# A change to a kernel

A Trainium2 kernel in Tile. Each change is traced through the code before it is run; then its result is given, and at the end why.

## The inputs

From the reference program:

~~~python
D_MODEL = 2048
BATCH = 1
SEQ = 256
DEPTH = 2
N_A_LAYERS = DEPTH // 2
N_B_LAYERS = DEPTH - N_A_LAYERS
CHUNK = 128
A_WIDTH = D_MODEL
A_GROUPS = 8
A_GROUP_DIM = A_WIDTH // A_GROUPS
HEAD_DIM = 64
N_Q_HEADS = D_MODEL // HEAD_DIM
N_KV_HEADS = 4
Q_PER_KV = N_Q_HEADS // N_KV_HEADS
WINDOW = 128
ROPE_THETA = 10000.0
D_FF = 4 * D_MODEL
LN_EPS = 1e-5
DEEPNORM_ALPHA = (2.0 * DEPTH) ** 0.25
DEEPNORM_BETA = (8.0 * DEPTH) ** -0.25
kernel_name = "yoco_sgu_swa_sink_deepnorm_trunk"
_drawn_inputs = setup_inputs
def setup_inputs(seed: int = 0) -> dict:
    key = jax.random.key(seed)
    ks = jax.random.split(key, 20)
    f32 = jnp.float32
    def nrm(k, shape, scale):
        return jax.random.normal(k, shape, f32) * scale
    x = jax.random.normal(ks[0], (BATCH, SEQ, D_MODEL), f32)
    a_w_in = nrm(ks[1], (N_A_LAYERS, D_MODEL, 2 * A_WIDTH), D_MODEL ** -0.5)
    a_b_in = nrm(ks[2], (N_A_LAYERS, 2 * A_WIDTH), 0.02)
    a_ln_v_g = 1.0 + nrm(ks[3], (N_A_LAYERS, A_WIDTH), 0.02)
    a_ln_v_b = nrm(ks[4], (N_A_LAYERS, A_WIDTH), 0.02)
    a_w_s = nrm(ks[5], (N_A_LAYERS, A_GROUPS, CHUNK, CHUNK), CHUNK ** -0.5)
    a_b_s = 1.0 + nrm(ks[6], (N_A_LAYERS, A_GROUPS, CHUNK), 0.1)
    a_w_out = nrm(ks[7], (N_A_LAYERS, A_WIDTH, D_MODEL), DEEPNORM_BETA * A_WIDTH ** -0.5)
    w_k = nrm(ks[8], (D_MODEL, N_KV_HEADS * HEAD_DIM), D_MODEL ** -0.5)
    w_v = nrm(ks[9], (D_MODEL, N_KV_HEADS * HEAD_DIM), DEEPNORM_BETA * D_MODEL ** -0.5)
    kv_w = jnp.concatenate([w_k, w_v], axis=-1)
    kv_b = nrm(ks[10], (2 * N_KV_HEADS * HEAD_DIM,), 0.02)
    b_w_q = nrm(ks[11], (N_B_LAYERS, D_MODEL, N_Q_HEADS * HEAD_DIM), D_MODEL ** -0.5)
    b_b_q = nrm(ks[12], (N_B_LAYERS, N_Q_HEADS * HEAD_DIM), 0.02)
    b_sinks = nrm(ks[13], (N_B_LAYERS, N_Q_HEADS), 1.0)
    b_w_o = nrm(ks[14], (N_B_LAYERS, N_Q_HEADS * HEAD_DIM, D_MODEL),
                DEEPNORM_BETA * (N_Q_HEADS * HEAD_DIM) ** -0.5)
    mlp_w_up = nrm(ks[15], (DEPTH, D_MODEL, D_FF), DEEPNORM_BETA * D_MODEL ** -0.5)
    mlp_w_down = nrm(ks[16], (DEPTH, D_FF, D_MODEL), DEEPNORM_BETA * D_FF ** -0.5)
    ln_g = 1.0 + nrm(ks[17], (DEPTH, 2, D_MODEL), 0.02)
    ln_b = nrm(ks[18], (DEPTH, 2, D_MODEL), 0.02)
    return {"x": x, "a_w_in": a_w_in, "a_b_in": a_b_in, "a_ln_v_g": a_ln_v_g,
            "a_ln_v_b": a_ln_v_b, "a_w_s": a_w_s, "a_b_s": a_b_s, "a_w_out": a_w_out,
            "kv_w": kv_w, "kv_b": kv_b, "b_w_q": b_w_q, "b_b_q": b_b_q,
            "b_sinks": b_sinks, "b_w_o": b_w_o, "mlp_w_up": mlp_w_up,
            "mlp_w_down": mlp_w_down, "ln_g": ln_g, "ln_b": ln_b}
def setup_inputs(seed=0):
    import zlib
    import numpy as np
    out = dict(_drawn_inputs(seed))
    spreads = {}
    factors = {'a_b_in': 8.0,
     'a_ln_v_g': 31.234,
     'a_ln_v_b': 31.882,
     'kv_b': 7.821,
     'b_b_q': 64.0,
     'b_sinks': 8.0,
     'a_b_s': 3.63,
     'b_w_q': 2.919}
    for name, (base, spread) in spreads.items():
        noise = np.random.default_rng([zlib.crc32(name.encode()), seed]).standard_normal(out[name].shape)
        drawn = base * np.exp(spread * noise) if base else spread * noise
        out[name] = __import__('jax').numpy.asarray(drawn.astype(out[name].dtype))
    for name, factor in factors.items():
        out[name] = (out[name] * factor).astype(out[name].dtype)
    return out
~~~

## The kernel

This version passes the check below.

~~~python
from contextlib import ExitStack
import numpy as np
import concourse.bass as bass
import concourse.tile as tile
from concourse import mybir
from concourse._compat import with_exitstack
from concourse.masks import make_identity
F32 = mybir.dt.float32
F32R = mybir.dt.float32r
AF = mybir.ActivationFunctionType
ALU = mybir.AluOpType
AX = mybir.AxisListType
P = 128
S = 256
NT = S // P
D = 2048
NK = D // P
DFF = 4 * D
NFC = DFF // D
HD = 64
NQH = D // HD
NKV = 4
QPK = NQH // NKV
NG = 8
ALPHA = 4.0 ** 0.25
EPS = 1e-5
NEG = -3.0e38
TILE = 1024
RAW_AHEAD = 3
SPLIT_AHEAD = 3
class Weights:
    def __init__(self, nc, pool, tiles):
        self.nc, self.pool, self.tiles = nc, pool, tiles
        self.raw, self.parts = {}, {}
        self.n_raw = self.n_split = self.n_used = 0
    def ahead(self, n_raw, n_split):
        nc = self.nc
        while self.n_split < min(n_split, len(self.tiles)):
            self._load(self.n_split + 1)
            raw = self.raw.pop(self.n_split)
            hi = self.pool.tile([P, TILE], F32R, tag="w_hi", bufs=SPLIT_AHEAD + 1, name="w_hi")
            lo = self.pool.tile([P, TILE], F32R, tag="w_lo", bufs=SPLIT_AHEAD + 1, name="w_lo")
            nc.scalar.copy(out=hi, in_=raw)
            nc.vector.tensor_tensor(out=lo, in0=raw, in1=hi.bitcast(F32), op=ALU.subtract)
            self.parts[self.n_split] = (hi, lo)
            self.n_split += 1
        self._load(n_raw)
    def _load(self, n):
        while self.n_raw < min(n, len(self.tiles)):
            raw = self.pool.tile([P, TILE], F32, tag="w_raw", bufs=RAW_AHEAD + 1, name="w_raw")
            self.nc.sync.dma_start(out=raw, in_=self.tiles[self.n_raw])
            self.raw[self.n_raw] = raw
            self.n_raw += 1
    def get(self):
        n = self.n_used
        self.n_used += 1
        self.ahead(n + 1 + RAW_AHEAD, n + 1 + SPLIT_AHEAD)
        return self.parts.pop(n)
@with_exitstack
def trunk(ctx: ExitStack, tc: tile.TileContext, t, out):
    nc = tc.nc
    const = ctx.enter_context(tc.tile_pool(name="const", bufs=1))
    wpool = ctx.enter_context(tc.tile_pool(name="wpool", bufs=1))
    big = ctx.enter_context(tc.tile_pool(name="big", bufs=1))
    bc = ctx.enter_context(tc.tile_pool(name="bc", bufs=2))
    work = ctx.enter_context(tc.tile_pool(name="work", bufs=2))
    small = ctx.enter_context(tc.tile_pool(name="small", bufs=2))
    psum = ctx.enter_context(tc.tile_pool(name="psum", bufs=2, space=bass.MemoryType.PSUM))
    def tiles_of(name):
        w = t[name]
        return [w[i] for i in range(w.shape[0])]
    weights = Weights(nc, wpool, [
        x for name in ("win_v", "win_u", "wout", "up0", "down0", "kv", "wq", "wo", "up1", "down1")
        for x in ([] if name.startswith("down") else
                  mlp_order(tiles_of(name), tiles_of("down" + name[2:])) if name.startswith("up") else
                  tiles_of(name))
    ])
    ident = const.tile([P, P], F32, name="ident")
    make_identity(nc, ident)
    half = const.tile([P, 1], F32, name="half")
    nc.gpsimd.memset(half, -0.5)
    def load_const(name, shape, eng=None):
        c = const.tile(shape, F32, name=f"c_{name}")
        (eng or nc.gpsimd).dma_start(out=c, in_=t[name])
        return c
    def load_wide(name):
        c = bc.tile([P, D], F32, tag="wide", name=f"b_{name}")
        nc.gpsimd.dma_start(out=c, in_=t[name].partition_broadcast(P))
        return c
    def split(dst_hi, dst_lo, src):
        nc.scalar.copy(out=dst_hi, in_=src)
        nc.vector.tensor_tensor(out=dst_lo, in0=src, in1=dst_hi.bitcast(F32), op=ALU.subtract)
    def rows_product(stat, fillers=None):
        ps = psum.tile([P, NT, 512], F32, tag="mm", name="ps_r")
        for i in range(NK // 2):
            hi, lo = weights.get()
            for j in range(2):
                k = 2 * i + j
                wh, wl = hi[:, j * 512:(j + 1) * 512], lo[:, j * 512:(j + 1) * 512]
                for tok in range(NT):
                    xh = stat[:, k, tok * P:(tok + 1) * P]
                    xl = stat[:, k, S + tok * P:S + (tok + 1) * P]
                    first, last = k == 0, k == NK - 1
                    nc.tensor.matmul(out=ps[:, tok, :], lhsT=xh, rhs=wh, start=first, stop=False)
                    nc.tensor.matmul(out=ps[:, tok, :], lhsT=xh, rhs=wl, start=False, stop=False)
                    nc.tensor.matmul(out=ps[:, tok, :], lhsT=xl, rhs=wh, start=False, stop=last)
            if fillers is not None:
                fillers(i)
        return ps
    def cols_product(stat, fillers=None):
        ps = psum.tile([P, 2, 2 * S], F32, tag="mm", name="ps_c")
        for i in range(NK // 4):
            hi, lo = weights.get()
            for j in range(4):
                k = 4 * i + j
                for b in range(2):
                    w = slice(j * 256 + b * P, j * 256 + (b + 1) * P)
                    first, last = k == 0, k == NK - 1
                    def high():
                        nc.tensor.matmul(out=ps[:, b, :], lhsT=hi[:, w], rhs=stat[:, k, :],
                                         start=first, stop=last)
                    def low():
                        nc.tensor.matmul(out=ps[:, b, 0:S], lhsT=lo[:, w], rhs=stat[:, k, 0:S],
                                         start=False, stop=False)
                    if last:
                        low()
                        high()
                    else:
                        high()
                        low()
            if fillers is not None:
                fillers(i)
        return ps
    def gather_halves(ps, bias=None):
        part = work.tile([P, 2, S], F32, tag="part", name="part")
        if bias is None:
            nc.scalar.copy(out=part, in_=ps[:, :, S:])
        else:
            for b in range(2):
                nc.scalar.activation(out=part[:, b, :], in_=ps[:, b, S:], func=AF.Identity,
                                     bias=bias[:, b:b + 1])
        full = work.tile([P, 2, S], F32, tag="full", name="full")
        nc.vector.tensor_tensor(out=full, in0=ps[:, :, 0:S], in1=part, op=ALU.add)
        return full
    def stats_tile():
        return small.tile([P, NT, 4, 6], F32, tag="stats", name="stats")
    def moments(stats, tok):
        mv = small.tile([P, 2], F32, tag="mv", bufs=4, name="mv")
        nc.vector.bn_aggr(out=mv, in_=stats[:, tok])
        ve = small.tile([P, 1], F32, tag="ve", bufs=4, name="ve")
        nc.vector.tensor_scalar(out=ve, in0=mv[:, 1:2], scalar1=EPS, scalar2=None, op0=ALU.add)
        rstd = small.tile([P, 1], F32, tag="rstd", bufs=4, name="rstd")
        nc.gpsimd.tensor_tensor(out=rstd, in0=ve, in1=half, op=ALU.pow)
        return mv[:, 0:1], rstd
    def norm_transposed(acc, stats, g, b, xT):
        ms = [moments(stats, tok) for tok in range(NT)]
        for q in range(4):
            pt = psum.tile([P, 4, S], F32, tag="aux", name="pt")
            for tok in range(NT):
                mu, rstd = ms[tok]
                a = acc[:, tok, q * 512:(q + 1) * 512]
                nc.vector.tensor_scalar(out=a, in0=a, scalar1=mu, scalar2=rstd,
                                        op0=ALU.subtract, op1=ALU.mult)
                for k in range(4):
                    nc.tensor.transpose(out=pt[:, k, tok * P:(tok + 1) * P],
                                        in_=a[:, k * P:(k + 1) * P], identity=ident)
            for h in range(2):
                f = work.tile([P, 2, S], F32, tag="full", name="f")
                for k in range(2):
                    kk = 4 * q + 2 * h + k
                    nc.vector.tensor_scalar(out=f[:, k, :], in0=pt[:, 2 * h + k, :],
                                            scalar1=g[:, kk:kk + 1], scalar2=b[:, kk:kk + 1],
                                            op0=ALU.mult, op1=ALU.add)
                kk = slice(4 * q + 2 * h, 4 * q + 2 * h + 2)
                split(xT[:, kk, 0:S], xT[:, kk, S:], f)
    def norm_rows(x, g, b):
        for q in range(4):
            s = slice(q * 512, (q + 1) * 512)
            wide = [P, NT, 512]
            nc.vector.tensor_tensor(out=x[:, :, s], in0=x[:, :, s],
                                    in1=g[:, s].unsqueeze(1).to_broadcast(wide), op=ALU.mult)
            nc.vector.tensor_tensor(out=x[:, :, s], in0=x[:, :, s],
                                    in1=b[:, s].unsqueeze(1).to_broadcast(wide), op=ALU.add)
    def residual(acc, ps, n, stats, scale):
        s = slice(n * 512, (n + 1) * 512)
        for tok in range(NT):
            nc.vector.scalar_tensor_tensor(out=acc[:, tok, s], in0=acc[:, tok, s], scalar=scale,
                                           in1=ps[:, tok, :], op0=ALU.mult, op1=ALU.add)
            if stats is not None:
                nc.vector.bn_stats(out=stats[:, tok, n, :], in_=acc[:, tok, s])
    def mlp(x, xT, g0, b0):
        stats = stats_tile()
        for fc in range(NFC):
            hT = big.tile([P, NK, 2 * S], F32R, tag="hT", name="hT")
            for c in range(NK // 2):
                ps = cols_product(xT)
                full = gather_halves(ps)
                nc.vector.scalar_tensor_tensor(out=full, in0=full, scalar=0.0, in1=full,
                                               op0=ALU.max, op1=ALU.mult)
                split(hT[:, 2 * c:2 * c + 2, 0:S], hT[:, 2 * c:2 * c + 2, S:], full)
                if fc == 0 and c == 1:
                    norm_rows(x, g0, b0)
            for n in range(4):
                ps = rows_product(hT)
                residual(x, ps, n, stats if fc == NFC - 1 else None, ALPHA if fc == 0 else 1.0)
        return stats
    x = big.tile([P, NT, D], F32, tag="xa", name="x")
    xT = big.tile([P, NK, 2 * S], F32R, tag="xT", name="xT")
    ln_c = load_const("ln_c", [P, 6, NK])
    with tc.tile_pool(name="gating", bufs=1) as gp:
        raw = gp.tile([P, NK, S], F32, tag="uT", name="raw")
        for q in range(8):
            s = slice(2 * q, 2 * q + 2)
            (nc.scalar if q % 2 else nc.gpsimd).dma_start(out=raw[:, s, :], in_=t["xT"][:, s, :])
            if q == 0:
                weights.ahead(2, 1)
            split(xT[:, s, 0:S], xT[:, s, S:], raw[:, s, :])
        bv = []
        for n in range(4):
            bv.append(gp.tile([P, 512], F32, tag="bv", bufs=2, name="bv"))
            nc.gpsimd.dma_start(out=bv[n], in_=t["b_in_v"][:, n * 512:(n + 1) * 512].partition_broadcast(P))
        lnv_g = load_wide("lnv_g")
        lnv_b = load_wide("lnv_b")
        bu = gp.tile([P, NK], F32, name="bu")
        nc.gpsimd.dma_start(out=bu, in_=t["b_in_u"])
        bs = gp.tile([P, NG * P], F32, name="bs")
        nc.gpsimd.dma_start(out=bs, in_=t["b_s"].partition_broadcast(P))
        wsT = gp.tile([P, NG, P], F32, name="wsT")
        nc.gpsimd.dma_start(out=wsT, in_=t["w_sT"])
        nc.gpsimd.affine_select(out=wsT, in_=wsT, compare_op=ALU.is_ge, fill=0.0, base=0,
                                pattern=[[0, NG], [1, P]], channel_multiplier=-1)
        nc.gpsimd.dma_start(out=x, in_=t["x"].rearrange("(b p) d -> p b d", p=P))
        v = gp.tile([P, NT, D], F32, name="v")
        vstats = stats_tile()
        for n in range(4):
            ps = rows_product(xT)
            s = slice(n * 512, (n + 1) * 512)
            for tok in range(NT):
                tmp = work.tile([P, 512], F32, tag="part", name="tmp")
                nc.vector.tensor_tensor(out=tmp, in0=ps[:, tok, :], in1=bv[n], op=ALU.add)
                nc.scalar.activation(out=v[:, tok, s], in_=tmp, func=AF.Gelu)
                nc.vector.bn_stats(out=vstats[:, tok, n, :], in_=v[:, tok, s])
        def norm_v():
            for tok in range(NT):
                mu, rstd = moments(vstats, tok)
                for q in range(4):
                    s = slice(q * 512, (q + 1) * 512)
                    nc.vector.scalar_tensor_tensor(out=v[:, tok, s], in0=v[:, tok, s], scalar=mu,
                                                   in1=lnv_g[:, s], op0=ALU.subtract, op1=ALU.mult)
                    nc.vector.scalar_tensor_tensor(out=v[:, tok, s], in0=v[:, tok, s], scalar=rstd,
                                                   in1=lnv_b[:, s], op0=ALU.mult, op1=ALU.add)
        uT = gp.tile([P, NK, S], F32, tag="uT", name="uT")
        yT = big.tile([P, NK, 2 * S], F32R, tag="hT", name="yT")
        def gate(g):
            ps = psum.tile([P, 2, NT, P], F32, tag="aux", name="ps_g")
            for b in range(2):
                for c in range(NT):
                    d = (2 * g + b) * P
                    nc.tensor.matmul(out=ps[:, b, c, :], lhsT=v[:, c, d:d + P], rhs=wsT[:, g, :],
                                     start=True, stop=True)
            sg = work.tile([P, 2 * NT, P], F32, tag="part", name="sg")
            nc.vector.tensor_tensor(
                out=sg, in0=ps.rearrange("p b c i -> p (b c) i"),
                in1=bs[:, g * P:(g + 1) * P].unsqueeze(1).to_broadcast([P, 2 * NT, P]), op=ALU.add)
            y = work.tile([P, 2, S], F32, tag="full", name="y")
            nc.vector.tensor_tensor(out=y, in0=sg.rearrange("p (b c) i -> p b (c i)", b=2),
                                    in1=uT[:, 2 * g:2 * g + 2, :], op=ALU.mult)
            split(yT[:, 2 * g:2 * g + 2, 0:S], yT[:, 2 * g:2 * g + 2, S:], y)
        for c in range(NK // 2):
            ps = cols_product(xT)
            full = gather_halves(ps)
            for b in range(2):
                kk = 2 * c + b
                nc.scalar.activation(out=uT[:, kk, :], in_=full[:, b, :], func=AF.Gelu,
                                     bias=bu[:, kk:kk + 1])
            if c == 0:
                norm_v()
            if c >= 2:
                gate(c - 2)
        gate(6)
        gate(7)
    stats = stats_tile()
    g0, b0 = load_wide("ln_g00"), load_wide("ln_b00")
    for n in range(4):
        residual(x, rows_product(yT), n, stats, ALPHA)
    xT = big.tile([P, NK, 2 * S], F32R, tag="xT", name="xT1")
    norm_transposed(x, stats, ln_c[:, 0], ln_c[:, 1], xT)
    stats = mlp(x, xT, g0, b0)
    g0, b0 = load_wide("ln_g01"), load_wide("ln_b01")
    xT = big.tile([P, NK, 2 * S], F32R, tag="xT", name="xT2")
    norm_transposed(x, stats, ln_c[:, 2], ln_c[:, 3], xT)
    with tc.tile_pool(name="attn", bufs=2) as attn:
        cos = attn.tile([P, S], F32, bufs=1, name="cos")
        nc.gpsimd.dma_start(out=cos, in_=t["cos"])
        sin = attn.tile([P, S], F32, bufs=1, name="sin")
        nc.gpsimd.dma_start(out=sin, in_=t["sin"])
        bk = attn.tile([P, 2], F32, bufs=1, name="bk")
        nc.gpsimd.dma_start(out=bk, in_=t["b_k"])
        bq = attn.tile([P, NK], F32, bufs=1, name="bq")
        nc.gpsimd.dma_start(out=bq, in_=t["b_q"])
        bvv = attn.tile([P, NKV * HD], F32, bufs=1, name="bvv")
        nc.gpsimd.dma_start(out=bvv, in_=t["b_v"].partition_broadcast(P))
        sink = attn.tile([P, NQH], F32, bufs=1, name="sink")
        nc.gpsimd.dma_start(out=sink, in_=t["sinks"].partition_broadcast(P))
        mask = attn.tile([P, 2 * P], F32, bufs=1, name="mask")
        nc.gpsimd.memset(mask, 0.0)
        nc.gpsimd.affine_select(out=mask, in_=mask, compare_op=ALU.is_gt, fill=NEG, base=0,
                                pattern=[[1, 2 * P]], channel_multiplier=-1)
        nc.gpsimd.affine_select(out=mask, in_=mask, compare_op=ALU.is_ge, fill=NEG, base=P,
                                pattern=[[-1, 2 * P]], channel_multiplier=1)
        def rope(ps, bias, out_, scale):
            full = gather_halves(ps, bias)
            swap = attn.tile([P, 2, S], F32, tag="swap", name="swap")
            for q in range(4):
                src, dst = slice((q ^ 1) * 32, (q ^ 1) * 32 + 32), slice(q * 32, q * 32 + 32)
                if q % 2:
                    nc.scalar.copy(out=swap[dst], in_=full[src])
                else:
                    nc.vector.tensor_copy(out=swap[dst], in_=full[src])
            both = [P, 2, S]
            for a, table in ((full, cos), (swap, sin)):
                nc.vector.scalar_tensor_tensor(out=a, in0=a, scalar=scale,
                                               in1=table.unsqueeze(1).to_broadcast(both),
                                               op0=ALU.mult, op1=ALU.mult)
            nc.vector.tensor_tensor(out=out_, in0=full, in1=swap, op=ALU.add)
        kr = attn.tile([P, 2, S], F32, bufs=1, name="kr")
        rope(cols_product(xT), bk, kr, 1.0)
        kT = attn.tile([P, NKV, S], F32, bufs=1, name="kT")
        for g in range(NKV):
            src = kr[(g % 2) * HD:(g % 2 + 1) * HD, g // 2, :]
            nc.vector.tensor_copy(out=kT[0:HD, g, :], in_=src)
            nc.scalar.copy(out=kT[HD:P, g, :], in_=src)
        ps = psum.tile([P, NT, 512], F32, tag="mm", name="ps_v")
        for i in range(NK // 4):
            hi, lo = weights.get()
            for j in range(4):
                k = 4 * i + j
                wh, wl = hi[:, j * 256:(j + 1) * 256], lo[:, j * 256:(j + 1) * 256]
                for tok in range(NT):
                    o = ps[:, tok, 0:256]
                    xh = xT[:, k, tok * P:(tok + 1) * P]
                    xl = xT[:, k, S + tok * P:S + (tok + 1) * P]
                    first, last = k == 0, k == NK - 1
                    nc.tensor.matmul(out=o, lhsT=xh, rhs=wh, start=first, stop=False)
                    nc.tensor.matmul(out=o, lhsT=xh, rhs=wl, start=False, stop=False)
                    nc.tensor.matmul(out=o, lhsT=xl, rhs=wh, start=False, stop=last)
        vv = attn.tile([P, NT, NKV * HD], F32, bufs=1, name="vv")
        nc.vector.tensor_tensor(out=vv, in0=ps[:, :, 0:256],
                                in1=bvv.unsqueeze(1).to_broadcast([P, NT, NKV * HD]), op=ALU.add)
        oT = big.tile([P, NK, 2 * S], F32R, tag="hT", name="oT")
        def attention(g, qT):
            units = [(0, 0, 8, 1), (1, 0, 4, 2), (1, 4, 4, 2)]
            st = {}
            def scores(u):
                n, h0, nh, nb = units[u]
                sc = psum.tile([P, 1024], F32, tag="aux", name="sc")
                w = nb * P
                for h in range(h0, h0 + nh):
                    r = slice((h % 2) * HD, (h % 2 + 1) * HD)
                    i = (h % 2) * (nh // 2) + (h - h0) // 2
                    nc.tensor.matmul(out=sc[:, i * w:(i + 1) * w],
                                     lhsT=qT[r, h // 2, n * P:(n + 1) * P], rhs=kT[r, g, 0:w],
                                     start=True, stop=True)
                p = attn.tile([P, nh, w], F32, tag="p", name="p")
                m = mask[:, 2 * P - w:].unsqueeze(1).to_broadcast([P, nh, w])
                nc.vector.tensor_tensor(out=p, in0=sc.rearrange("p (h k) -> p h k", h=nh), in1=m,
                                        op=ALU.add)
                sk = sink[:, g * QPK + h0:g * QPK + h0 + nh].rearrange("p (j r) -> p r j", r=2)
                top = small.tile([P, nh], F32, tag="top", bufs=3, name="top")
                nc.vector.reduce_max(out=top, in_=p, axis=AX.X)
                top2 = top.rearrange("p (r j) -> p r j", r=2)
                nc.vector.tensor_tensor(out=top2, in0=top2, in1=sk, op=ALU.max)
                es = small.tile([P, nh], F32, tag="es", bufs=3, name="es")
                nc.vector.tensor_tensor(out=es.rearrange("p (r j) -> p r j", r=2), in0=sk, in1=top2,
                                        op=ALU.subtract)
                nc.vector.tensor_scalar(out=top, in0=top, scalar1=-1.0, scalar2=None, op0=ALU.mult)
                den = small.tile([P, nh], F32, tag="den", bufs=3, name="den")
                for i in range(nh):
                    nc.scalar.activation(out=p[:, i, :], in_=p[:, i, :], func=AF.Exp,
                                         bias=top[:, i:i + 1], accum_out=den[:, i:i + 1])
                nc.scalar.activation(out=es, in_=es, func=AF.Exp)
                rinv = small.tile([P, nh], F32, tag="rinv", bufs=3, name="rinv")
                nc.vector.tensor_tensor(out=rinv, in0=den, in1=es, op=ALU.add)
                nc.vector.reciprocal(out=rinv, in_=rinv)
                st["p", u], st["rinv", u] = p, rinv
            def flip(u):
                n, h0, nh, nb = units[u]
                p = st["p", u]
                ps = psum.tile([P, 8, P], F32, tag="aux", name="ps_p")
                for i in range(nh):
                    for b in range(nb):
                        nc.tensor.transpose(out=ps[:, i * nb + b, :], in_=p[:, i, b * P:(b + 1) * P],
                                            identity=ident)
                pT = attn.tile([P, 8, P], F32, tag="pT", name="pT")
                nc.scalar.copy(out=pT[:, 0:4, :], in_=ps[:, 0:4, :])
                nc.vector.tensor_copy(out=pT[:, 4:8, :], in_=ps[:, 4:8, :])
                st["pT", u] = pT
            def values(u):
                n, h0, nh, nb = units[u]
                pT = st["pT", u]
                if h0 == 0:
                    st["o", n] = attn.tile([P, QPK, HD], F32, tag="o", name="o")
                ps = psum.tile([P, nh, HD], F32, tag="aux", name="ps_o")
                for h in range(nh):
                    i = (h % 2) * (nh // 2) + h // 2
                    for b in range(nb):
                        nc.tensor.matmul(out=ps[:, h, :], lhsT=pT[:, i * nb + b, :],
                                         rhs=vv[:, b, g * HD:(g + 1) * HD],
                                         start=b == 0, stop=b == nb - 1)
                r = st["rinv", u].rearrange("p (r j) -> p j r", r=2)
                nc.vector.tensor_tensor(
                    out=st["o", n][:, h0:h0 + nh, :].rearrange("p (j r) d -> p j r d", r=2),
                    in0=ps.rearrange("p (j r) d -> p j r d", r=2),
                    in1=r.unsqueeze(3).to_broadcast([P, nh // 2, 2, HD]), op=ALU.mult)
            def turn(n):
                ps = psum.tile([P, 4, P], F32, tag="aux", name="ps_t")
                o = st["o", n].rearrange("p h d -> p (h d)")
                for b in range(4):
                    nc.tensor.transpose(out=ps[:, b, :], in_=o[:, b * P:(b + 1) * P], identity=ident)
                s = slice(n * P, (n + 1) * P)
                split(oT[:, 4 * g:4 * g + 4, s], oT[:, 4 * g:4 * g + 4, S + n * P:S + (n + 1) * P], ps)
            return [lambda: scores(0), lambda: scores(1), lambda: flip(0), lambda: scores(2),
                    lambda: values(0), lambda: flip(1), lambda: turn(0), lambda: values(1),
                    lambda: flip(2), lambda: values(2), lambda: turn(1)]
        steps = []
        def do_step(_):
            for _ in range(2):
                if steps:
                    steps.pop(0)()
        for g in range(NKV):
            qT = attn.tile([P, 4, S], F32, tag="qT", name="qT")
            for c in range(2):
                ps = cols_product(xT, do_step)
                rope(ps, bq[:, 4 * g + 2 * c:4 * g + 2 * c + 2], qT[:, 2 * c:2 * c + 2, :], HD ** -0.5)
            while steps:
                steps.pop(0)()
            if g == 0:
                norm_rows(x, g0, b0)
            steps = attention(g, qT)
        stats = stats_tile()
        g0, b0 = load_wide("ln_g10"), load_wide("ln_b10")
        for n in range(4):
            residual(x, rows_product(oT, do_step if n == 0 else None), n, stats, ALPHA)
    xT = big.tile([P, NK, 2 * S], F32R, tag="xT", name="xT3")
    norm_transposed(x, stats, ln_c[:, 4], ln_c[:, 5], xT)
    stats = mlp(x, xT, g0, b0)
    g0, b0 = load_wide("ln_g11"), load_wide("ln_b11")
    for tok in range(NT):
        mu, rstd = moments(stats, tok)
        for q in range(4):
            s = slice(q * 512, (q + 1) * 512)
            a = x[:, tok, s]
            nc.vector.scalar_tensor_tensor(out=a, in0=a, scalar=mu, in1=g0[:, s],
                                           op0=ALU.subtract, op1=ALU.mult)
            nc.vector.scalar_tensor_tensor(out=a, in0=a, scalar=rstd, in1=b0[:, s],
                                           op0=ALU.mult, op1=ALU.add)
            nc.sync.dma_start(out=out[tok * P:(tok + 1) * P, s], in_=a)
def mlp_order(up, down):
    n_up, n_down = len(up) // NFC, len(down) // NFC
    order = []
    for fc in range(NFC):
        order += up[fc * n_up:(fc + 1) * n_up] + down[fc * n_down:(fc + 1) * n_down]
    return order
def row_tiles(w):
    k, n = w.shape
    return w.reshape(k // 256, 2, P, n // 512, 512).transpose(3, 0, 2, 1, 4).reshape(-1, P, TILE)
def col_tiles(w):
    k, n = w.shape
    return w.reshape(k // 512, 4, P, n // 256, 256).transpose(3, 0, 2, 1, 4).reshape(-1, P, TILE)
def by_partition(v):
    return v.reshape(-1, P).T
def tables():
    f32 = np.float32
    freq = f32(10000.0) ** (-np.arange(0, HD, 2, dtype=f32) / f32(HD))
    ang = np.arange(S, dtype=f32)[:, None] * freq[None, :]
    cos, sin = np.cos(ang).T, np.sin(ang).T
    return np.concatenate([cos] * 4).astype(f32), np.concatenate([-sin, sin] * 2).astype(f32)
def layout(i):
    a = {k: np.asarray(v) for k, v in i.items()}
    x = a["x"][0]
    d = {"x": x, "xT": x.reshape(S, NK, P).transpose(2, 1, 0)}
    d["win_v"], d["win_u"] = row_tiles(a["a_w_in"][0][:, D:]), col_tiles(a["a_w_in"][0][:, :D])
    d["wout"] = row_tiles(a["a_w_out"][0])
    kv, kb = a["kv_w"], NKV * HD
    d["kv"] = np.concatenate([col_tiles(kv[:, :kb]), col_tiles(kv[:, kb:])])
    d["wq"], d["wo"] = col_tiles(a["b_w_q"][0]), row_tiles(a["b_w_o"][0])
    for l in range(2):
        d[f"up{l}"] = col_tiles(a["mlp_w_up"][l])
        d[f"down{l}"] = np.concatenate(
            [row_tiles(a["mlp_w_down"][l][fc * D:(fc + 1) * D]) for fc in range(NFC)])
    d["b_in_v"], d["b_in_u"] = a["a_b_in"][:, D:], by_partition(a["a_b_in"][0, :D])
    d["lnv_g"], d["lnv_b"] = a["a_ln_v_g"], a["a_ln_v_b"]
    d["b_s"] = a["a_b_s"].reshape(1, NG * P)
    d["w_sT"] = a["a_w_s"][0].transpose(2, 0, 1)
    g, b = a["ln_g"], a["ln_b"]
    d["ln_c"] = np.stack([by_partition(v) for v in (g[0, 0], b[0, 0], g[0, 1], b[0, 1], g[1, 0], b[1, 0])], 1)
    for l in range(2):
        for s in range(2):
            d[f"ln_g{l}{s}"], d[f"ln_b{l}{s}"] = g[l, s][None], b[l, s][None]
    d["cos"], d["sin"] = tables()
    d["b_k"], d["b_v"] = by_partition(a["kv_b"][:kb]), a["kv_b"][None, kb:]
    d["b_q"] = by_partition(a["b_b_q"][0])
    d["sinks"] = a["b_sinks"]
    return {k: np.ascontiguousarray(v) for k, v in d.items()}
def kernel(**inputs):
    import concourse.bacc as bacc
    from concourse.bass_utils import run_bass_kernel_spmd
    arrays = layout(inputs)
    nc = bacc.Bacc("TRN2", target_bir_lowering=False, num_devices=1)
    t = {k: nc.dram_tensor(f"in_{k}", v.shape, mybir.dt.from_np(v.dtype), kind="ExternalInput").ap()
         for k, v in arrays.items()}
    out = nc.dram_tensor("out", (S, D), F32, kind="ExternalOutput").ap()
    with tile.TileContext(nc) as tc:
        trunk(tc, t, out)
    r = run_bass_kernel_spmd(nc, [{f"in_{k}": v for k, v in arrays.items()}], core_ids=[0])
    return r.results[0]["out"].reshape(1, S, D)
~~~

## The check

Each version is built for the chip and then run in the instruction-level simulator with its race detector on. The run must end, and the outputs must be finite and agree with the reference within bounds. A version can fail by a data race, a semaphore race, a deadlock, NaN or inf, wrong values, a read of memory that it has not written, or a refusal by the build. The simulator fills memory that was never written with NaN and refuses most reads of bytes that still belong to an earlier tile. Tile gives a tile its slot at its first write; tiles of one tag take their slots in the order in which the code first writes them, while other ready work may be reordered; a deadlock over slots is found when the kernel is built.

## Change 1, to the kernel above

~~~diff
--- before.py
+++ after.py
@@ -29,28 +29,38 @@
 RAW_AHEAD = 3
 SPLIT_AHEAD = 3
 class Weights:
-    def __init__(self, nc, pool, tiles):
-        self.nc, self.pool, self.tiles = nc, pool, tiles
+    def __init__(self, tc, pool, tiles):
+        self.tc, self.nc, self.pool, self.tiles = tc, tc.nc, pool, tiles
+        self.others = []
         self.raw, self.parts = {}, {}
         self.n_raw = self.n_split = self.n_used = 0
     def ahead(self, n_raw, n_split):
         nc = self.nc
         while self.n_split < min(n_split, len(self.tiles)):
-            self._load(self.n_split + 1)
+            self.load(self.n_split + 1)
             raw = self.raw.pop(self.n_split)
             hi = self.pool.tile([P, TILE], F32R, tag="w_hi", bufs=SPLIT_AHEAD + 1, name="w_hi")
             lo = self.pool.tile([P, TILE], F32R, tag="w_lo", bufs=SPLIT_AHEAD + 1, name="w_lo")
-            nc.scalar.copy(out=hi, in_=raw)
-            nc.vector.tensor_tensor(out=lo, in0=raw, in1=hi.bitcast(F32), op=ALU.subtract)
+            for s in self.pieces(self.n_split):
+                nc.scalar.copy(out=hi[:, s], in_=raw[:, s])
+                nc.vector.tensor_tensor(out=lo[:, s], in0=raw[:, s], in1=hi[:, s].bitcast(F32),
+                                        op=ALU.subtract)
             self.parts[self.n_split] = (hi, lo)
             self.n_split += 1
-        self._load(n_raw)
-    def _load(self, n):
+        self.load(n_raw)
+    def pieces(self, n):
+        return [slice(0, TILE // 2), slice(TILE // 2, TILE)] if n == 0 else [slice(0, TILE)]
+    def load(self, n):
         while self.n_raw < min(n, len(self.tiles)):
             raw = self.pool.tile([P, TILE], F32, tag="w_raw", bufs=RAW_AHEAD + 1, name="w_raw")
-            self.nc.sync.dma_start(out=raw, in_=self.tiles[self.n_raw])
+            for s in self.pieces(self.n_raw):
+                self.dma(raw[:, s], self.tiles[self.n_raw][:, s])
             self.raw[self.n_raw] = raw
             self.n_raw += 1
+            if self.others:
+                self.dma(*self.others.pop(0))
+    def dma(self, out, in_):
+        self.tc.keep_in_program_order(self.nc.sync.dma_start(out=out, in_=in_))
     def get(self):
         n = self.n_used
         self.n_used += 1
@@ -69,7 +79,7 @@
     def tiles_of(name):
         w = t[name]
         return [w[i] for i in range(w.shape[0])]
-    weights = Weights(nc, wpool, [
+    weights = Weights(tc, wpool, [
         x for name in ("win_v", "win_u", "wout", "up0", "down0", "kv", "wq", "wo", "up1", "down1")
         for x in ([] if name.startswith("down") else
                   mlp_order(tiles_of(name), tiles_of("down" + name[2:])) if name.startswith("up") else
@@ -79,6 +89,8 @@
     make_identity(nc, ident)
     half = const.tile([P, 1], F32, name="half")
     nc.gpsimd.memset(half, -0.5)
+    warm = const.tile([P, 1], F32, name="warm")
+    nc.scalar.activation(out=warm, in_=half, func=AF.Gelu)
     def load_const(name, shape, eng=None):
         c = const.tile(shape, F32, name=f"c_{name}")
         (eng or nc.gpsimd).dma_start(out=c, in_=t[name])
@@ -206,38 +218,46 @@
         return stats
     x = big.tile([P, NT, D], F32, tag="xa", name="x")
     xT = big.tile([P, NK, 2 * S], F32R, tag="xT", name="xT")
-    ln_c = load_const("ln_c", [P, 6, NK])
     with tc.tile_pool(name="gating", bufs=1) as gp:
         raw = gp.tile([P, NK, S], F32, tag="uT", name="raw")
         for q in range(8):
-            s = slice(2 * q, 2 * q + 2)
-            (nc.scalar if q % 2 else nc.gpsimd).dma_start(out=raw[:, s, :], in_=t["xT"][:, s, :])
-            if q == 0:
-                weights.ahead(2, 1)
-            split(xT[:, s, 0:S], xT[:, s, S:], raw[:, s, :])
-        bv = []
+            for k in ([slice(0, 1), slice(1, 2)] if q == 0 else [slice(2 * q, 2 * q + 2)]):
+                weights.dma(raw[:, k, :], t["xT"][:, k, :])
+                if k.start == 0:
+                    weights.load(1)
+                split(xT[:, k, 0:S], xT[:, k, S:], raw[:, k, :])
+            weights.ahead(q + 2, q + 1 if q < SPLIT_AHEAD else 0)
+        bv = gp.tile([P, D], F32, name="bv")
         for n in range(4):
-            bv.append(gp.tile([P, 512], F32, tag="bv", bufs=2, name="bv"))
-            nc.gpsimd.dma_start(out=bv[n], in_=t["b_in_v"][:, n * 512:(n + 1) * 512].partition_broadcast(P))
-        lnv_g = load_wide("lnv_g")
-        lnv_b = load_wide("lnv_b")
+            s = slice(n * 512, (n + 1) * 512)
+            weights.others.append((bv[:, s], t["b_in_v"][:, s].partition_broadcast(P)))
+        bs = gp.tile([P, NG * P], F32, name="bs")
+        wsT = gp.tile([P, NG, P], F32, name="wsT")
+        lnv_g = bc.tile([P, D], F32, tag="wide", name="lnv_g")
+        lnv_b = bc.tile([P, D], F32, tag="wide", name="lnv_b")
         bu = gp.tile([P, NK], F32, name="bu")
-        nc.gpsimd.dma_start(out=bu, in_=t["b_in_u"])
-        bs = gp.tile([P, NG * P], F32, name="bs")
-        nc.gpsimd.dma_start(out=bs, in_=t["b_s"].partition_broadcast(P))
-        wsT = gp.tile([P, NG, P], F32, name="wsT")
-        nc.gpsimd.dma_start(out=wsT, in_=t["w_sT"])
-        nc.gpsimd.affine_select(out=wsT, in_=wsT, compare_op=ALU.is_ge, fill=0.0, base=0,
-                                pattern=[[0, NG], [1, P]], channel_multiplier=-1)
-        nc.gpsimd.dma_start(out=x, in_=t["x"].rearrange("(b p) d -> p b d", p=P))
+        ln_c = const.tile([P, 6, NK], F32, name="ln_c")
+        weights.others.append((wsT, t["w_sT"]))
+        for w, name in ((lnv_g, "lnv_g"), (lnv_b, "lnv_b")):
+            for s in (slice(0, D // 2), slice(D // 2, D)):
+                weights.others.append((w[:, s], t[name][:, s].partition_broadcast(P)))
+        weights.others.append((bu, t["b_in_u"]))
+        weights.others.append((bs, t["b_s"].partition_broadcast(P)))
+        for b in range(NT):
+            for s in (slice(0, D // 2), slice(D // 2, D)):
+                weights.others.append((x[:, b, s], t["x"][b * P:(b + 1) * P, s]))
+        weights.others.append((ln_c, t["ln_c"]))
         v = gp.tile([P, NT, D], F32, name="v")
         vstats = stats_tile()
         for n in range(4):
             ps = rows_product(xT)
+            if n == 1:
+                nc.gpsimd.affine_select(out=wsT, in_=wsT, compare_op=ALU.is_ge, fill=0.0, base=0,
+                                        pattern=[[0, NG], [1, P]], channel_multiplier=-1)
             s = slice(n * 512, (n + 1) * 512)
             for tok in range(NT):
                 tmp = work.tile([P, 512], F32, tag="part", name="tmp")
-                nc.vector.tensor_tensor(out=tmp, in0=ps[:, tok, :], in1=bv[n], op=ALU.add)
+                nc.vector.tensor_tensor(out=tmp, in0=ps[:, tok, :], in1=bv[:, s], op=ALU.add)
                 nc.scalar.activation(out=v[:, tok, s], in_=tmp, func=AF.Gelu)
                 nc.vector.bn_stats(out=vstats[:, tok, n, :], in_=v[:, tok, s])
         def norm_v():
~~~

### Trace

1. The diff, in order.
- `Weights` takes `tc` and gains `others`. Tile 0 is split and loaded in two 512-column pieces. `load` pops one entry of `others` per new weight tile. `dma` issues on `nc.sync` under `tc.keep_in_program_order`.
- `warm`, a [P,1] const tile, is written by a Gelu activation of `half`.
- The `ln_c` load moves. The xT loads move to the sync queue, with `weights.ahead(q + 2, q + 1 if q < SPLIT_AHEAD else 0)` after each q.
- `bv` becomes one [P,2048] tile. bv, wsT, lnv_g, lnv_b, bu, bs, x and ln_c are filled from `others`.
- `affine_select` on wsT moves behind the second rows_product. The bias add reads `bv[:, s]`.

2. Weight slots, tag `w_raw`, 4 slots.
- q=0: `load(1)` brings tile 0, `ahead(2,1)` splits 0 and loads 1. q=1: `ahead(3,2)` splits 1, loads 2. q=2: `ahead(4,3)` splits 2, loads 3.
- From q=3 nothing more is split, but loading continues. q=3 loads 4 (slot of 0), q=4 loads 5 (slot of 1), q=5 loads 6 (slot of 2), q=6 loads 7 (slot of 3), q=7 loads 8 (slot of 4).
- Splits 0, 1 and 2 are traced earlier, so 4, 5 and 6 close. Tiles 7 and 8 need splits 3 and 4, which are traced later, in `get`. That is more than the ring holds, so it needs following.

3. Does load 7 close a cycle?
- It waits for split 3, traced in get 0 (`ahead(4,4)`). Behind load 7 on the ordered sync stream is the xT piece of q=7, and the xT split of q=7 on ScalarE and VectorE waits for that piece. In code order split 3 follows that xT split.
- If the two compute engines kept code order, there would be a cycle. They are not marked: only the DMAs go through `keep_in_program_order`. The xT split of q=7 is not ready, since its DMA has not been issued.
- Split 3 is ready: raw 3 was loaded at q=2, and hi/lo tile 3 is the fourth of four slots, in tag order. Ready work may go ahead, so split 3 runs, slot 3 is released, load 7 goes, then xT q=7. No cycle, provided the keep call orders only the DMAs that are passed to it.

4. Does load 8 close one?
- It needs split 4, traced in get 1. That takes hi/lo slot 0, released by the matmuls of get 0 (k=0 and 1).
- Those read hi/lo 0 and xT k=0,1, all from q=0, into a fresh `mm` PSUM slot. Nothing in that chain sits behind load 8, and xT q=7 is ahead of load 8. Closed.

5. Steady state. Get 0 to get 5 find tiles up to 8 already loaded, so `load(n+4)` adds nothing. Get 6 is `ahead(10,10)`: load 9 takes slot 1, released by split 5 (get 2), and then one `others` entry is popped. Split 9 takes hi slot 1, released by get 5's matmuls. A middle trip, get 16: load 19, split 19, slot of 15, released at get 12 for raw and get 15 for hi. No wait points forward.

6. Are the moved loads written, in trace order, before their first read? `others` holds 4 + 1 + 4 + 1 + 1 + 4 + 1 = 16 entries, popped at gets 6 to 21. During the prologue it is empty, so nothing pops early.
- bv0 at get 6, bv1 at get 7; n=0 evacuates after get 7 and reads bv0. bv2 and bv3 come at gets 8 and 9; n=1 reads bv1 after get 15.
- wsT at get 10; `affine_select` comes after `rows_product` of n=1, that is after get 15. Its in-place write then follows the DMA, and `gate` reads later.
- lnv_g and lnv_b at gets 11 to 14, bu at 15, bs at 16; norm_v, the uT bias and gate all come after get 32.
- x at gets 17 to 20, halves of both token blocks covering 2 x 2048 columns; read in `residual` after the gating. ln_c at get 21; read in norm_transposed.
Every byte has a writer under its own name.

7. Tag order. `wide` has 2 slots: lnv_g first written at get 11, lnv_b at get 13, then ln_g00 and ln_b00 after norm_v's reads. `uT`: raw, then uT, with raw's last reader an xT split. The order matches the code, and both waits point back.

8. Shapes and legality.
- `raw[:, k, :]` with k one or two planes matches `t["xT"][:, k, :]` and the xT slices. q=0 covers planes 0 and 1; q=7 covers 14 and 15.
- Tile 0's halves are [128,512] on both sides, and both halves of hi and lo get written; matmul j=0 reads the first half.
- The slice bitcast keeps 4-byte elements. Broadcast sources are [1,1024] or [1,512] rows, plain F32 copies with no cast, accumulate or transpose, which by the Trainium skill's DMA page may go from the sync queue.
- `warm` reads `half`, which a memset wrote; nothing reads `warm`.

9. Completion order. All these DMAs share the sync queue, and the Trainium skill's DMA page says completion there is not FIFO. Consumers are ordered by Tile's own waits on each DMA, pieces of one tile included, so queue order is not relied on. The pieces are disjoint bytes.

10. Space per partition.
- const: 512 + 32 + 32 + 384 = 960. wpool: 12 x 4096 = 49152. big: 16384 + 32768 + 32768 = 81920. bc: 16384. work: 8192. small: 384 + 384 + 384 = 1152. Sum 157760.
- gating: uT 16384, bv 8192, bs 4096, wsT 4096, v 16384, bu 64 = 49216.
- Total 206976 bytes. The SBUF page gives about 208 KiB usable, 212992. About 6000 bytes remain.

11. Neighbours. On GpSimd the moved `affine_select` sits before norm_v's `pow`, with no shared tile. PSUM use is unchanged: the same tags and the same start/stop flags.

12. Weighing. No wrong value, unwritten read or space fault was found. The riskiest new access is load 7 into the slot of raw 3, ahead of its split in code order. It closes because split 3 is ready and only the DMAs are held in program order. The remaining doubt is how widely `keep_in_program_order` holds, whose definition is not printed. The forecast is a pass, with a build-time deadlock as the alternative.

Verdict before the run: it passes the check (chance of passing: 77 in 100).

### Result

The version passed the check.

## Why change 1 passed

A near version deadlocked:

~~~text
DeadlockException: Deadlock detected!
Tile v_158 (needed by I-298, InstActivation from kernel.py::261) is waiting for a slot of tag 'v' (without tag= or offset=, a tile's tag is its name) of pool 'gating' (bufs=1); all of that tag's slots are held by bv_151.
Tile b_ln_g00_1657 (needed by I-1658, InstDMACopy from kernel.py::100) is waiting for a slot of tag 'wide' of pool 'bc' (bufs=2); all of that tag's slots are held by lnv_b_155, lnv_g_154.
Tile tmp_457 (needed by I-458, InstTensorTensor from kernel.py::260) is waiting for a slot of tag 'part' of pool 'work' (bufs=2); all of that tag's slots are held by tmp_296, tmp_300.
[cut]
~~~

From that version to this one:

~~~diff
--- before.py
+++ after.py
@@ -228,5 +228,5 @@
                 split(xT[:, k, 0:S], xT[:, k, S:], raw[:, k, :])
             weights.ahead(q + 2, q + 1 if q < SPLIT_AHEAD else 0)
-        bv = gp.tile([P, D], F32, tag="v", name="bv")
+        bv = gp.tile([P, D], F32, name="bv")
         for n in range(4):
             s = slice(n * 512, (n + 1) * 512)
@@ -252,5 +252,5 @@
         for n in range(4):
             ps = rows_product(xT)
-            if n == 0:
+            if n == 1:
                 nc.gpsimd.affine_select(out=wsT, in_=wsT, compare_op=ALU.is_ge, fill=0.0, base=0,
                                         pattern=[[0, NG], [1, P]], channel_multiplier=-1)
~~~

The easiest place to break is the lifetime of `bv`. Its four column pieces are loaded at gets 6 to 9, and the last is read by the bias add of n=3. `v` is first written by the Gelu of n=0. Both are therefore live from n=0 to n=3, and `bv = gp.tile([P, D], F32, name="bv")` gives `bv` its own tag and slot.

The near version wrote `tag="v"` in a pool with `bufs=1`. Its message names two waits of the cycle, and the code links them: `v_158`, needed by I-298, waits for the slot held by `bv_151`. `bv_151` is released only after the n=3 adds. Those queue behind `tmp_457`, which waits because both `part` slots are held by `tmp_296` and `tmp_300`, whose readers are Gelus writing `v`. The wait of `b_ln_g00_1657` is likely downstream: `norm_v` reads `lnv_g` and `lnv_b` but needs `v`. The check states that a tile takes its slot at its first write; that it keeps the slot until its last reader fits the message, where `bv_151` still holds the slot.

The same edit moves `affine_select` from n=0 to n=1. `wsT` is loaded at get 10, while n=0 ends at get 7, so in the near version the mask would precede its load. That fault is not run, since the build stopped first; `if n == 1:` comes after get 15.

On a chip. No chip run of this version is shown, and a pass in the simulator leaves that open.

The trace in hindsight. The forecast was right. Step 6 decided most of it: its 16 entries at gets 6 to 21 recount correctly, and it puts `affine_select` after the get-10 load of `wsT`. Step 7 examined the slot waits of `wide` and `uT` but not `bv` beside `v`; that risk closes only through step 10's separate 8192 and 16384 bytes, which recount to 206976 in total. Step 3 rested on an unprinted definition, that `keep_in_program_order` orders only the DMAs passed to it; the result settles that loads 7 and 8 close no cycle in this build, though not the definition itself.

To carry over. When loads are spread over later steps through a queue such as `others`, count at which `get` each entry is issued and check that every in-place user comes after it. Check also that a tile loaded this way shares no one-slot tag with a tile first written before its last read, where that read depends, directly or through other slots, on that write.
